# A change to a kernel

A Trainium2 kernel in raw Bass. Each change is traced through the code before it is run; then its result is given, and at the end why.

## The inputs

From the reference program:

~~~python
D_MODEL = 1024
BATCH = 1
SEQ = 512
DEPTH = 2
HEAD_DIM = 64
ATTN_HEADS = 8
ATTN_KV_HEADS = 2
ATTN_GROUP = ATTN_HEADS // ATTN_KV_HEADS
WINDOW = 128
ATTN_BLOCK = 128
ROPE_THETA = 10000.0
RET_HEADS = 4
RET_DK = 64
RET_DV = 64
RET_CHUNK = 128
GLA_HEADS = 4
GLA_DK = 32
GLA_DV = 64
GLA_CHUNK = 64
GLA_GATE_RANK = 16
GLA_GATE_NORMALIZER = 16.0
EPS = 1e-6
ATTN_W = ATTN_HEADS * HEAD_DIM
RET_W = RET_HEADS * RET_DV
GLA_W = GLA_HEADS * GLA_DV
D_MIX = ATTN_W + RET_W + GLA_W
IN_SIZES = (
    ATTN_HEADS * HEAD_DIM, ATTN_KV_HEADS * HEAD_DIM, ATTN_KV_HEADS * HEAD_DIM, ATTN_W,
    RET_HEADS * RET_DK, RET_HEADS * RET_DK, RET_HEADS * RET_DV, RET_W,
    GLA_HEADS * GLA_DK, GLA_HEADS * GLA_DK, GLA_HEADS * GLA_DV, GLA_W,
    GLA_GATE_RANK,
)
D_IN = sum(IN_SIZES)
IN_SPLITS = [int(s) for s in np.cumsum(IN_SIZES)[:-1]]
GRID_W = 64
CTX_LEN = 256
Q_BLOCK = 128
NEG_INF = -1e30
A_Q_HEADS = 8
A_KV_HEADS = 2
A_GROUP = A_Q_HEADS // A_KV_HEADS
B_HEADS = 8
def setup_inputs(seed=0):
    out = dict(first_inputs(seed))
    for name, value in second_inputs(seed + 1).items():
        if name != "x":
            out[name + "_2"] = value
    return out
def setup_inputs(seed=0):
    import zlib
    import numpy as np
    out = dict(_drawn_inputs(seed))
    spreads = {}
    factors = {'b_mod': 2.86,
     'pre_norm_gain': 3.553,
     'post_norm_gain': 6.371,
     'attn_sinks': 8.0,
     'gla_gate_b': 8.0,
     'gla_norm_gain': 8.0,
     'ev_sink_2': 8.0,
     'ev_q_norm_2': 6.237,
     'od_qk_norm_2': 8.0,
     'od_lambda_2': 8.0,
     'od_subln_2': 2.746}
    for name, (base, spread) in spreads.items():
        noise = np.random.default_rng([zlib.crc32(name.encode()), seed]).standard_normal(out[name].shape)
        drawn = base * np.exp(spread * noise) if base else spread * noise
        out[name] = __import__('jax').numpy.asarray(drawn.astype(out[name].dtype))
    for name, factor in factors.items():
        out[name] = (out[name] * factor).astype(out[name].dtype)
    return out
~~~

## The kernel

This version passes the check below. Parts that the changes do not touch are left out, as marked.

~~~python
from contextlib import ExitStack
import math
import numpy as np
import concourse.bass as bass
from concourse import mybir
F32 = mybir.dt.float32
F32R = mybir.dt.float32r
BF16 = mybir.dt.bfloat16
I32 = mybir.dt.int32
U32 = mybir.dt.uint32
ALU = mybir.AluOpType
ACT = mybir.ActivationFunctionType
AX = mybir.AxisListType.X
P = 128
D = 1024
KT = D // P
S = 512
CTX = 256
XT = S // P
CT = CTX // P
TOK = S + CTX
DEPTH = 2
EPS = 1e-6
NEG = -1e30
HALF = 512
# ... lines 26 to 36 left out
    at, cols = 0, {}
# ... lines 38 to 41 left out
STATIC_COLS, STATIC_W = _layout([("ident", P), ("ones", P)])
# ... lines 43 to 57 left out
    src, dst = np.arange(P)[:, None], np.arange(P)[None, :]
# ... lines 59 to 65 left out
    part = np.arange(P)[:, None] // 64
# ... lines 67 to 84 left out
        half = width // 4
# ... lines 86 to 91 left out
        for name, parts in (("cos", cos), ("sin", sin)):
# ... lines 93 to 96 left out
    def __init__(self, sem):
        self.sem, self.planned = sem, 0
    def plan(self, n):
        before = self.planned
        self.planned += n
        return before
class Steps:
    def __init__(self, eng, sem):
        self.eng, self.sem, self.n = eng, sem, 0
    def mark(self, ins):
        self.n += 1
        ins.then_inc(self.sem, 1)
        return self.n
    def chain(self, ins):
        self.eng.wait_ge(self.sem, self.mark(ins))
def build(nc, a, out):
    with ExitStack() as ctx:
        base = (nc.sbuf_base + 31) // 32 * 32
        room = nc.sbuf_usable_end - base
        place = [0]
        def at(name, shape, dt, offset):
            assert offset + int(np.prod(shape[1:])) * mybir.dt.size(dt) <= room, (name, offset)
            return nc.alloc_sbuf_tensor_at(name, shape, dt, offset=base + offset)
        def static(name, shape, dt=F32):
            t = at(name, shape, dt, place[0])
            place[0] += (int(np.prod(shape[1:])) * mybir.dt.size(dt) + 31) // 32 * 32
            return t
        def region(start):
            where = [start]
            def take(name, shape, dt=F32):
                t = at(name, shape, dt, where[0])
                where[0] += (int(np.prod(shape[1:])) * mybir.dt.size(dt) + 31) // 32 * 32
                return t
            take.where = where
            return take
        def signal(name):
            return Signal(ctx.enter_context(nc.semaphore(name)))
        ps = ctx.enter_context(nc.psum_tensor("ps", [P, 8, HALF], F32))
        X = static("x_tokens", [P, XT + CT, D])
        ht_at = place[0]
        HT = static("h_transposed", [P, 2, KT, TOK], F32R)
# ... lines 138 to 141 left out
        aux_at = place[0]
# ... lines 143 to 145 left out
        gate_rows = static("gate_rows", [P, 4, D])
        mod_cols = static("mod_columns", [P, 8, KT, 2])
        c_raw = static("c_raw", [P, 3, KT])
# ... lines 149 to 155 stand in the diff
        identb = static("ident_bf16", [P, P], BF16)
        window = static("window_bf16", [P, 2 * P], BF16)
        small_at, SMALL = place[0], 5696
        arena = small_at + SMALL
        ident = con[:, slice(*STATIC_COLS["ident"])]
        ones = con[:, slice(*STATIC_COLS["ones"])]
# ... lines 162 to 174 stand in the diff
        w_hi_ready, w_lo_ready, w_used = signal("w_hi_ready"), signal("w_lo_ready"), signal("w_used")
        phase_done = signal("phase_done")
        out_landed = signal("out_landed")
        dve_step, act_step, pool_step = signal("dve_step"), signal("act_step"), signal("pool_step")
        units_done = {"act": 0, "pool": 0, "pe": 0}
        phases_done = {"pe": 0, "act": 0, "dve": 0, "pool": 0}
        def phase_end(eng, name):
            phases_done[name] += 1
# ... lines 183 to 189 stand in the diff
        stream = []
        ring = {"weight": [], "mod": []}
        def ring_slot(sp, kind):
            u = len(stream)
            if u >= 4:
                before, n = stream[u - 4]
                sp.wait_ge((w_lo_ready if before == "weight" else mod_unit).sem, n + 1)
# ... lines 197 to 203 left out
        def weights_high(act, k, n):
            i = units_done["act"]
            units_done["act"] += 1
            u = ring["weight"][i]
            act.wait_ge(w_landed[u % 4].sem, 16 * (u // 4 + 1))
            if i >= 2:
                act.wait_ge(w_used.sem, i - 1)
            act.activation(w_hi[:, i % 2, 0:k * n], w_raw[:, u % 4, 0:k * n], ACT.Copy).then_inc(w_hi_ready.sem, 1)
        def weights_low(pool, k, n):
            i = units_done["pool"]
            units_done["pool"] += 1
            u = ring["weight"][i]
            pool.wait_ge(w_hi_ready.sem, i + 1)
            pool.tensor_tensor(w_lo[:, i % 2, 0:k * n], w_raw[:, u % 4, 0:k * n],
                               w_hi[:, i % 2, 0:k * n].bitcast(F32), ALU.subtract).then_inc(w_lo_ready.sem, 1)
# ... lines 219 to 228 left out
        mod_unit, mod_summed, mod_turned, mod_kept = (signal(n) for n in ("mod_unit", "mod_summed", "mod_turned", "mod_kept"))
        mod_ready = signal("mod_bias_cleared")
        turns_before = []
        class ModJob:
# ... lines 233 to 288 left out
            def turn(self, pe):
                pe.wait_ge(mod_summed.sem, self.k + 1)
                for r in range(self.turns):
                    m = self.turn0 + r
                    if m >= 2:
                        pe.wait_ge(mod_kept.sem, m - 1)
# ... lines 295 to 301 left out
                    ins.then_inc(mod_turned.sem, 1)
            def keep(self, act):
# ... lines 304 to 315 stand in the diff
                    for n, kind, gain, targets in vectors for half in range(2)]
        class Modulation:
            def __init__(self, jobs, other_loads):
                self.jobs, self.other_loads = jobs, other_loads
# ... lines 320 to 333 left out
            def scalar(self, act):
                for job in self.jobs:
# ... lines 336 to 421 stand in the diff
                    weights_high(act, 2, HALF)
# ... lines 423 to 431 left out
        class MixTransposed:
# ... lines 433 to 463 left out
            def vector(self, dve):
                for g, (kt, tiles) in enumerate(self.groups):
# ... lines 466 to 471 left out
                    ins.then_inc(ht_low.sem, 1)
# ... lines 473 to 476 left out
        acc_ready, acc_free = signal("acc_ready"), signal("acc_free")
        class Linear:
            def __init__(self, w, chunks, dst, mods=()):
                self.w, self.chunks, self.dst = w, chunks, dst
                self.mods = list(mods) + [[]] * (len(chunks) - len(mods))
                self.a0 = acc_ready.plan(sum(len(t) - 1 for _, _, t in chunks))
                self.f0 = acc_free.plan(sum(len(t) for _, _, t in chunks))
# ... lines 484 to 494 stand in the diff
                            jobs[0].load(sp, q)
# ... lines 496 to 498 left out
            def scalar(self, act):
                before = []
                for c, ((c0, n, tiles), jobs) in enumerate(zip(self.chunks, self.mods)):
                    steps = self.beside["act"].get(c, [])
                    for q in range(4):
                        if c or q >= 2:
# ... lines 505 to 510 stand in the diff
                    before = jobs
                for job in before:
                    job.keep(act)
# ... lines 514 to 523 stand in the diff
                    for q in range(4):
# ... lines 525 to 528 left out
            def tensor(self, pe):
                first = 0
                for (c0, n, tiles), jobs in zip(self.chunks, self.mods):
                    for q in range(4):
# ... lines 533 to 539 stand in the diff
                                kt = 2 * q + j
                                if first == 0 and i == 0:
                                    wait_features(pe, self.source, kt)
                                ins = matmul3(pe, ps[:, i % 6, 0:n], [HT[:, s, kt, t * P:(t + 1) * P] for s in range(2)],
                                              [w[s][:, j, :] for s in range(2)], start=(kt == 0), stop=(kt == KT - 1))
                            if q == 3 and t != tiles[-1]:
                                ins.then_inc(acc_ready.sem, 1)
                        ins.then_inc(w_used.sem, 1)
# ... lines 548 to 550 left out
                    first += len(tiles)
# ... lines 552 to 597 stand in the diff
                pass
# ... lines 599 to 602 left out
        class Attention:
            TURN_BANK, SUM_BANK = 7, 6
# ... lines 605 to 649 left out
            def wait(self, eng, s, count):
                if count > 0:
                    eng.wait_ge(s.sem, self.b[s] + count)
# ... lines 653 to 814 left out
                    ins = dve.tensor_scalar(x["dst"], sums, self.st[:, 5, r:r + 1], None, ALU.mult)
                elif x["kind"] == "gated":
                    self.wait(dve, s_norm, 2 * s + 2)
                    ins = dve.tensor_tensor(x["dst"], sums, x["other"], ALU.mult)
                else:
                    ins = dve.tensor_copy(x["dst"], sums)
# ... lines 821 to 873 left out
            def square(self, act, s):
                o = self.order[s]
                self.wait(act, s_out, s + 1)
                self.wait(act, s_squared, o)
                act.activation(self.squares[3], self.steps[s]["dst"], ACT.Square, accum_out=self.squares[0][:, o:o + 1]).then_inc(s_squared.sem, 1)
# ... lines 879 to 895 left out
        def turn(srcs):
            return [("turn", s.shape[1], i * P, s) for i, s in enumerate(srcs)]
        class Pieces:
            def __init__(self, groups, pool=None):
                self.groups, self.pool = groups, pool
                self.t0 = made.plan(len(groups))
                self.kept = []
                free = 0
                for g in groups:
                    if "mask" in g or free % 2:
                        s = kept_v
                    else:
                        s = kept_a
                    free += "mask" not in g
                    self.kept.append((s, s.plan(1) + 1))
# ... lines 911 to 942 left out
                            ins = eng.tensor_scalar(dst, src, group["scale"], None, ALU.mult)
# ... lines 944 to 956 left out
            def __init__(self, act=None, dve=None, pool=None, sp=None):
                none = lambda eng: None
                self.scalar, self.vector, self.gpsimd, self.sync = act or none, dve or none, pool or none, sp or none
# ... lines 960 to 962 left out
        f_out, f_added = signal("ffn_out_ready"), signal("ffn_out_added")
# ... lines 964 to 970 stand in the diff
                self.w_in, self.w_out, self.T = w_in, w_out, tiles
# ... lines 972 to 980 left out
                for p, part in enumerate(self.parts):
# ... lines 982 to 984 left out
                    for h in range(2):
                        u += len(part)
                        self.out_unit[p, h] = self.w0 + u
# ... lines 988 to 993 stand in the diff
                for p, part in enumerate(self.parts):
# ... lines 995 to 1017 left out
            def scalar(self, act):
                n, before = self.T * P, None
                w, k = self.segs[0][1], len(self.segs)
                for p, part in enumerate(self.parts):
                    for g in part:
# ... lines 1023 to 1029 left out
                        act.wait_ge(w_used.sem, self.gate_unit[g])
# ... lines 1031 to 1035 left out
                    for i in range(2 * len(part)):
                        weights_high(act, 2, HALF)
                        if i == 1:
                            self.split_hidden(act, before, True)
                            before = None
# ... lines 1041 to 1049 stand in the diff
                    for g in part:
                        if g:
# ... lines 1052 to 1057 left out
                        before = g
                    for i in range(2 * len(part)):
                        weights_low(pool, 2, HALF)
                        if i == 1:
# ... lines 1062 to 1068 stand in the diff
                    for g in part:
                        for _ in range(3 if len(part) == 3 else 4):
                            if units:
                                job, q = units.pop(0)
                                job.sum(dve, q)
                        self.wait(dve, f_silu, g + 1)
                        dve.wait_ge(w_used.sem, self.up_unit[g])
                        self.wait(dve, f_low, 2 * g)
                        for a in range(2):
                            view = lambda z: z[:, a, 0:n].rearrange("p (s w) -> p s w", w=w)
# ... lines 1079 to 1086 stand in the diff
                            else:
                                dve.wait_ge(w_used.sem, self.out_unit[p, h])
                            if p == 0:
                                ins = dve.tensor_copy(y, ps[:, t, :])
                            else:
# ... lines 1092 to 1097 stand in the diff
                    for g in part:
                        for what, free in ((0, f_silu), (4, f_full)):
                            for half in range(2):
                                w = weights_use(pe, 4, GROUP)
                                if half == 0:
                                    self.wait(pe, free, g if free is f_silu else 2 * g)
                                    if what and p and g == part[0] and self.mods[p - 1]:
                                        job = self.mods[p - 1][-1]
                                        pe.wait_ge(mod_kept.sem, job.turn0 + job.turns)
                                for a in range(2):
                                    for s, (c0, n) in enumerate(self.segs):
                                        bank = what + a * k + s
                                        if half == 0 and p and g == part[0] and bank < self.T:
                                            self.wait(pe, f_added, i - self.T + bank + 1)
# ... lines 1112 to 1147 left out
        take = region(arena)
# ... lines 1149 to 1154 left out
        turns = at("turns", [P, XT, 2, 64], F32, take.where[0] - 2 * XT * 2 * 64 * 4 - 640 * 4)
        angle = at("angle", [P, XT, 2, 64], F32, aux_at)
        take = region(aux_at)
# ... lines 1158 to 1187 left out
        take = region(ht_at)
# ... lines 1189 to 1197 left out
        take = region(ht_at)
# ... lines 1199 to 1207 left out
        take = region(levels_at)
# ... lines 1209 to 1214 left out
        schedule = []
# ... lines 1216 to 1223 left out
            def sp(eng):
                for dst, src in early:
                    eng.dma_start(dst, src, allow_slow_non_contiguous=True).then_inc(early_landed.sem, 16)
# ... lines 1227 to 1289 left out
            def sp(eng):
                if l:
                    sp_waits_phase(eng, barrier)
                for dst, src in small_loads:
                    eng.dma_start(dst, src, allow_slow_non_contiguous=True).then_inc(load_in.sem, 16)
# ... lines 1295 to 1313 left out
                def step(eng):
                    eng.wait_ge(sines_ready.sem, 3)
                    linear.wait_copied(eng, chunk)
                    for t in range(XT):
                        x = P1[:, t, c0:c1]
                        dve_s.chain(rotate(eng, dve_s, x, x, cos1[:, t, which], sin1[:, t, which], (c1 - c0) // 64, 1, 32, rope_tmp_one))
                return step
            def silu_columns(c0, n, chunk, t):
                def step(eng):
                    linear.wait_copied(eng, chunk)
                    x = P1[:, t, c0:c0 + n]
                    eng.activation(x, x, ACT.Silu)
# ... lines 1326 to 1476 left out
            def __init__(self):
                n = len(LEVELS)
                self.b = {s: s.plan(n) for s in (g_sub, g_ref, g_fac, g_ql, g_kl)}
                self.b[g_mm], self.b[g_cp] = g_mm.plan(n + 1), g_cp.plan(n + 1)
            def wait(self, eng, s, n):
                if n > 0:
                    eng.wait_ge(s.sem, self.b[s] + n)
# ... lines 1484 to 1545 left out
        take = region(arena)
# ... lines 1547 to 1552 left out
        take = region(ht_at)
        rope_p2 = at("rope_tmp_pool_two", [P, 64], F32, EV_END)
        latent_junk = at("latent_squares", [P, 384], F32, EV_END + 4 * 64)
        take = region(ht_at)
# ... lines 1557 to 1560 left out
        take = region(ht_at)
# ... lines 1562 to 1567 left out
        take = region(arena)
        PO = take("proj_odd", [P, XT + CT, OD_IN])
        rope_tmp_odd = take("rope_tmp_odd", [P, 640])
        take = region(ht_at)
# ... lines 1572 to 1602 left out
            def sp(eng):
                sp_waits_phase(eng, barrier)
                for dst, src in small_loads:
                    eng.dma_start(dst, src, allow_slow_non_contiguous=True).then_inc(load_in.sem, 16)
# ... lines 1607 to 1748 left out
        def layer_odd():
            g = lambda i: a["norm_g_2"][1, i]
            small_loads = [
                (con2[:, :], a["two"]),
                (qk_gain[:, :, :], a["od_qk_norm_2"][0].partition_broadcast(P)),
# ... lines 1754 to 1765 stand in the diff
                                   lambda t, c0, n: PO[:, t, c0:c0 + n], [[job] for job in jobs]))
            linear = schedule[-1]
            parts = [(t, 0, 10) if t < XT else (t, 8, 10) for t in allt]
            m0, r0 = ms_ready.plan(1), rstd_ready.plan(4)
            def lambda_sums(eng):
                eng.wait_ge(load_in.sem, loaded)
# ... lines 1772 to 1774 left out
                eng.tensor_reduce(lam_sum[:, :], lam_prod[:, :, :], AX, ALU.add).then_inc(lambda_summed.sem, 1)
# ... lines 1776 to 1790 left out
                def step(eng):
                    c = slice(15 * i, 15 * i + 15)
                    eng.wait_ge(ms_ready.sem, m0 + 1)
                    eng.tensor_tensor(headr[:, c], headms[:, c], half64[:, c], ALU.pow).then_inc(rstd_ready.sem, 1)
# ... lines 1795 to 1808 left out
            def rotate_diff(c0, chunk):
                def step(eng):
                    linear.wait_copied(eng, chunk)
                    for t in xt:
# ... lines 1813 to 1818 stand in the diff
            groups = []
# ... lines 1820 to 1855 left out
        schedule.append(Work(act=lambda eng: eng.wait_ge(x_landed.sem, 16 * XT)))
# ... lines 1857 to 1920 left out
~~~

## The check

Each version is built for the chip and then run in the instruction-level simulator with its race detector on. The run must end, and the outputs must be finite and agree with the reference within bounds. A version can fail by a data race, a semaphore race, a deadlock, NaN or inf, wrong values, a read of memory that it has not written, or a refusal by the build. The simulator fills memory that was never written with NaN and refuses most reads of bytes that still belong to an earlier tile.

## Change 1, to the kernel above

~~~diff
--- before.py
+++ after.py
@@ -149,7 +149,7 @@
         c_act = static("c_act", [P, 2, KT, 2])
         mod_bias = static("mod_bias", [P, 2, HALF])
         mod_gain = static("mod_gain", [P, HALF])
-        sumsq = static("sumsq", [P, 2, 8])
+        sumsq = static("sumsq", [P, 3, 8])
         meansq = static("meansq", [P, 2, 8])
         rstd = static("rstd", [P, 32])
         minus_half = static("minus_half", [P, 32])
@@ -162,13 +162,17 @@
         mod_acc_aux = at("mod_acc_aux", [P, 2, 2, HALF], F32, aux_at + 2 * D * 2)
         mod_acc_gates = at("mod_acc_gates", [P, 2, 2, HALF], F32, gate_rows_at)
         take = region(arena)
-        xn = take("x_normed", [P, XT + CT, D])
-        junk = take("square_junk", [P, D])
-        h_full = take("h_full", [P, 2, HALF])
+        take("y_room", [P, XT + CT, D])
+        square_junk = take("square_junk", [P, D])
+        h_full = take("h_full", [P, 4, HALF])
+        row_scales = take("row_scales", [P, XT + CT, P])
+        y_junk = take("y_square_junk", [P, HALF])
+        ffn_y_junk = at("ffn_y_square_junk", [P, HALF], F32, aux_at)
+        ffn_square_junk = at("ffn_square_junk", [P, D], F32, aux_at + D * 4)
+        ffn_row_scales = at("ffn_row_scales", [P, XT + CT, P], F32, aux_at + 2 * D * 4)
         take = region(arena)
         Y = take("y_tokens", [P, XT + CT, D])
         act_t = take("ffn_hidden", [P, 2, 6, TOK], F32R)
-        res_junk = at("residual_junk", [P, D], F32, arena + (XT + CT) * D * 4)
         dve_s = act_s = pool_s = None
         load_in = signal("inputs_landed")
         w_landed = [signal(f"w_landed{i}") for i in range(4)]
@@ -183,7 +187,9 @@
             eng.drain().then_inc(phase_done.sem, 1)
             eng.wait_ge(phase_done.sem, 4 * phases_done[name])
         def flows(phase):
-            return isinstance(phase, (NormTransposed, MixTransposed)) or isinstance(phase, FirstWeights) or (isinstance(phase, Residual) and not phase.last)
+            if isinstance(phase, (Linear, FeedForward)):
+                return phase.residual is not None
+            return isinstance(phase, (NormTransposed, MixTransposed, FirstWeights)) or (isinstance(phase, Residual) and not phase.last)
         def sp_waits_phase(sp, n):
             assert not (n and flows(schedule[n - 1]))
             sp.wait_ge(phase_done.sem, 4 * sum(not flows(p) for p in schedule[:n]))
@@ -304,12 +310,14 @@
                 for r in range(self.turns):
                     m = self.turn0 + r
                     act.wait_ge(mod_turned.sem, m + 1)
+                    root = 1.0 if self.kind == "shift" else D ** 0.5
                     if self.kind == "gate":
-                        ins = act.activation(gate_rows[:, self.targets[r], self.half * HALF:(self.half + 1) * HALF], ps[:, 6 + m % 2, :], ACT.Copy)
+                        ins = act.activation(gate_rows[:, self.targets[r], self.half * HALF:(self.half + 1) * HALF], ps[:, 6 + m % 2, :],
+                                             ACT.Copy, scale=root)
                     else:
                         n = len(self.conds)
                         ins = act.activation(mod_cols[:, self.targets[0], 4 * self.half:4 * self.half + 4, 0:n].rearrange("p j r -> p r j"),
-                                             ps[:, 6 + m % 2, 0:4 * n].rearrange("p (r j) -> p r j", j=4), ACT.Copy)
+                                             ps[:, 6 + m % 2, 0:4 * n].rearrange("p (r j) -> p r j", j=4), ACT.Copy, scale=root)
                     ins.then_inc(mod_kept.sem, 1)
         def mod_jobs(w, bias, vectors, conds, acc):
             return [ModJob(w, bias, kind, gain, conds, targets, half, n * D + half * HALF, acc)
@@ -336,86 +344,127 @@
                     job.keep(act)
             def gpsimd(self, pool):
                 pass
-        sq_ready, ms_ready, rstd_ready, xn_ready = (signal(n) for n in ("squares_ready", "meansq_ready", "rstd_ready", "xn_ready"))
+        sq_ready, ms_ready, rstd_ready, scales_ready = (signal(n) for n in ("squares_ready", "meansq_ready", "rstd_ready", "row_scales_ready"))
         ht_turned, ht_high, ht_full, ht_low = (signal(n) for n in ("ht_turned", "ht_high", "ht_full", "ht_low"))
+        ht_turned_ctx = signal("ht_turned_ctx")
         def wait_features(pe, source, kt):
             pe.wait_ge(ht_low.sem, source.g0 + (kt + 1) * len(source.groups) // KT)
         def wait_bank(pe, source, bank):
             if bank in source.bank_done:
                 pe.wait_ge(source.bank_signal.sem, source.bank_done[bank])
-        x_added = signal("x_added")
-        def row_rstd(pool, which, t, squares):
-            pool.wait_ge(sq_ready.sem, squares)
-            ms = meansq[:, which, t:t + 1]
-            pool_s.chain(pool.tensor_scalar(ms, sumsq[:, which, t:t + 1], 1.0 / D, EPS, ALU.mult, ALU.add))
-            pool.tensor_tensor(rstd[:, 8 * which + t:8 * which + t + 1], ms, minus_half[:, 0:1], ALU.pow).then_inc(rstd_ready.sem, 1)
+        x_added, y_squared, y_rstd = signal("x_added"), signal("y_squared"), signal("y_rstd_ready")
         class NormTransposed:
-            def __init__(self, with_ctx, shift, scale, prime, sp=None):
-                self.prime, self.sp = prime, sp
-                self.before = schedule[-1]
-                self.added = self.before.x0 if isinstance(self.before, Residual) else None
+            def __init__(self, with_ctx, shift, scale, prime):
+                self.prime = prime
+                self.host, self.added, self.ahead = None, None, []
                 self.T = XT + (CT if with_ctx else 0)
+                self.order = list(range(self.T))
+                if isinstance(schedule[-1], Residual):
+                    before = schedule[-1]
+                    before.norm, self.host, self.added = self, before.host, before
+                    self.ahead = list(range(before.T, self.T))
+                    self.order = self.ahead + list(range(before.T))
+                ffn = isinstance(self.host, FeedForward)
+                self.junk, self.diag = (ffn_square_junk, ffn_row_scales) if ffn else (square_junk, row_scales)
+                self.place = {t: i for i, t in enumerate(self.order)}
                 self.shift, self.scale = shift, scale
                 self.q0, self.r0 = sq_ready.plan(self.T), rstd_ready.plan(self.T)
-                self.x0 = xn_ready.plan(self.T)
+                self.x0 = scales_ready.plan(self.T)
                 kinds = [(0, range(0, XT)), (1, range(XT, XT + CT))][:1 + with_ctx]
                 self.groups = [(kt, r, tiles) for kt in range(KT) for r, tiles in kinds]
-                self.t0 = ht_turned.plan(len(self.groups))
+                self.t0, self.tc0 = ht_turned.plan(KT), ht_turned_ctx.plan(KT * with_ctx)
                 self.g0 = ht_low.plan(len(self.groups))
                 self.h0 = ht_high.plan(len(self.groups))
                 self.f0 = ht_full.plan(len(self.groups))
-                self.bank_signal = ht_full
-                self.bank_done = {b: self.f0 + len(self.groups) - 8 + b + 1 for b in range(8)}
+                if with_ctx:
+                    x_banks, ctx_banks = [4, 5, 7, 0, 2, 3, 4, 5], [6, 6, 1, 1, 6, 6, 7, 7]
+                    self.spot = {(kt, 0): (x_banks[kt], 0) for kt in range(KT)}
+                    self.spot.update({(kt, 1): (ctx_banks[kt], kt % 2 * CT * P) for kt in range(KT)})
+                else:
+                    self.spot = {(kt, 0): (kt, 0) for kt in range(KT)}
+                self.bank_signal, self.bank_done = ht_full, {}
+                for g, (kt, r, tiles) in enumerate(self.groups):
+                    self.bank_done[self.spot[kt, r][0]] = self.f0 + g + 1
+            def square(self, act, t):
+                if self.added is not None and t not in self.ahead:
+                    act.wait_ge(x_added.sem, self.added.x0 + t + 1)
+                i = self.place[t]
+                if i:
+                    act.wait_ge(sq_ready.sem, self.q0 + i)
+                act.activation(self.junk[:, :], X[:, t, :], ACT.Square, accum_out=sumsq[:, 2, t:t + 1]).then_inc(sq_ready.sem, 1)
+            def factor(self, pool, t):
+                pool.wait_ge(sq_ready.sem, self.q0 + self.place[t] + 1)
+                ms = meansq[:, 1, t:t + 1]
+                pool_s.chain(pool.tensor_scalar(ms, sumsq[:, 2, t:t + 1], D * EPS, None, ALU.add))
+                pool.tensor_tensor(rstd[:, 8 + t:9 + t], ms, minus_half[:, 0:1], ALU.pow).then_inc(rstd_ready.sem, 1)
+            def diagonal(self, act, t):
+                act.wait_ge(rstd_ready.sem, self.r0 + self.place[t] + 1)
+                act.activation(self.diag[:, t, :], ident, ACT.Copy, scale=rstd[:, 8 + t:9 + t]).then_inc(scales_ready.sem, 1)
             def scalar(self, act):
-                for _ in range(2):
-                    weights_high(act, *self.prime)
-                for step in range(self.T + 1):
-                    t = step
-                    if t < self.T:
-                        if self.added is not None and t < self.before.T:
-                            act.wait_ge(x_added.sem, self.added + t + 1)
-                        act.wait_ge(sq_ready.sem, self.q0 + t)
-                        act.activation(junk[:, :], X[:, t, :], ACT.Square, accum_out=sumsq[:, 1, t:t + 1]).then_inc(sq_ready.sem, 1)
-                    t = step - 1
-                    if t >= 0:
-                        act.wait_ge(rstd_ready.sem, self.r0 + t + 1)
-                        act.activation(xn[:, t, :], X[:, t, :], ACT.Copy, scale=rstd[:, 8 + t:9 + t]).then_inc(xn_ready.sem, 1)
+                if self.added is None:
+                    for step in range(self.T + 1):
+                        if step < self.T:
+                            self.square(act, step)
+                        if step == self.T:
+                            weights_high(act, *self.prime)
+                        if step:
+                            self.diagonal(act, step - 1)
+                weights_high(act, *self.prime)
                 for g, (kt, r, tiles) in enumerate(self.groups):
                     n = len(tiles) * P
                     act.wait_ge(ht_full.sem, self.f0 + g + 1)
-                    act.activation(HT[:, 0, kt, tiles[0] * P:tiles[0] * P + n], h_full[:, g % 2, 0:n], ACT.Copy).then_inc(ht_high.sem, 1)
+                    act.activation(HT[:, 0, kt, tiles[0] * P:tiles[0] * P + n], h_full[:, g % 4, 0:n], ACT.Copy).then_inc(ht_high.sem, 1)
             def vector(self, dve):
                 for g, (kt, r, tiles) in enumerate(self.groups):
                     n = len(tiles) * P
-                    dve.wait_ge(ht_turned.sem, self.t0 + g + 1)
-                    if g >= 2:
-                        dve.wait_ge(ht_low.sem, self.g0 + g - 1)
-                    dve.tensor_scalar(h_full[:, g % 2, 0:n], ps[:, g % 8, 0:n], mod_cols[:, self.scale, kt, r:r + 1],
+                    bank, c0 = self.spot[kt, r]
+                    dve.wait_ge((ht_turned_ctx if r else ht_turned).sem, (self.tc0 if r else self.t0) + kt + 1)
+                    if g >= 4:
+                        dve.wait_ge(ht_low.sem, self.g0 + g - 3)
+                    dve.tensor_scalar(h_full[:, g % 4, 0:n], ps[:, bank, c0:c0 + n], mod_cols[:, self.scale, kt, r:r + 1],
                                       mod_cols[:, self.shift, kt, r:r + 1], ALU.mult, ALU.add).then_inc(ht_full.sem, 1)
             def gpsimd(self, pool):
-                weights_low(pool, *self.prime)
-                for t in range(self.T):
-                    row_rstd(pool, 1, t, self.q0 + t + 1)
+                if self.added is None:
+                    for t in range(self.T):
+                        self.factor(pool, t)
                 weights_low(pool, *self.prime)
                 for g, (kt, r, tiles) in enumerate(self.groups):
+                    if g == 2 * len(self.groups) // KT:
+                        weights_low(pool, *self.prime)
                     n = len(tiles) * P
                     hi = HT[:, 0, kt, tiles[0] * P:tiles[0] * P + n]
                     pool.wait_ge(ht_full.sem, self.f0 + g + 1)
                     pool.wait_ge(ht_high.sem, self.h0 + g + 1)
-                    pool.tensor_tensor(HT[:, 1, kt, tiles[0] * P:tiles[0] * P + n], h_full[:, g % 2, 0:n], hi.bitcast(F32),
+                    pool.tensor_tensor(HT[:, 1, kt, tiles[0] * P:tiles[0] * P + n], h_full[:, g % 4, 0:n], hi.bitcast(F32),
                                        ALU.subtract).then_inc(ht_low.sem, 1)
+            def turn(self, pe, t, kts, first, last):
+                pe.wait_ge(scales_ready.sem, self.x0 + self.place[t] + 1)
+                r = int(t >= XT)
+                for kt in kts:
+                    bank, c0 = self.spot[kt, r]
+                    if first:
+                        first(bank)
+                    col = c0 + (t - (XT if r else 0)) * P
+                    ins = pe.matmul(ps[:, bank, col:col + P], X[:, t, kt * P:(kt + 1) * P], self.diag[:, t, :], start=True, stop=True)
+                    if last:
+                        ins.then_inc((ht_turned_ctx if r else ht_turned).sem, 1)
             def tensor(self, pe):
-                for g, (kt, r, tiles) in enumerate(self.groups):
-                    if g >= 8:
-                        pe.wait_ge(ht_full.sem, self.f0 + g - 7)
-                    for i, t in enumerate(tiles):
-                        if kt == 0:
-                            pe.wait_ge(xn_ready.sem, self.x0 + t + 1)
-                        ins = pe.transpose(ps[:, g % 8, i * P:(i + 1) * P], xn[:, t, kt * P:(kt + 1) * P], ident)
-                    ins.then_inc(ht_turned.sem, 1)
+                free = lambda bank: self.host.bank_free(pe, bank) if self.host is not None else None
+                xt, ct = list(range(XT)), list(range(XT, self.T))
+                if not ct:
+                    for t in xt:
+                        self.turn(pe, t, range(KT), free if t == 0 else None, t == xt[-1])
+                    return
+                for tiles, kts in sorted(((xt, range(6)), (ct, range(4))), key=lambda z: self.place[z[0][0]]):
+                    for t in tiles:
+                        self.turn(pe, t, kts, free if t == tiles[0] else None, t == tiles[-1])
+                full = lambda kt, r: pe.wait_ge(ht_full.sem, self.f0 + 2 * kt + r + 1)
+                for tiles, kts, read in ((xt, (6,), [(0, 0)]), (xt, (7,), [(1, 0)]), (ct, (4, 5), [(0, 1), (1, 1)]), (ct, (6, 7), [(2, 0)])):
+                    full(*read[-1])
+                    for t in tiles:
+                        self.turn(pe, t, kts, None, t == tiles[-1])
             def sync(self, sp):
-                if self.sp:
-                    self.sp(sp)
+                pass
         class FirstWeights:
             def scalar(self, act):
                 for _ in range(2):
@@ -484,11 +533,27 @@
                 self.w0 = w_used.plan(4 * len(chunks))
                 self.residual = None
                 self.source = schedule[-1]
-                self.beside = {"dve": {}, "act": {}, "pool": {}}
+                self.beside = {"dve": {}, "act": {}, "pool": {}, "sp": {}}
+            def wait_sums(self, eng, c, i):
+                if i < len(self.chunks[c][2]) - 1:
+                    eng.wait_ge(acc_ready.sem, self.a0 + sum(len(t) - 1 for _, _, t in self.chunks[:c]) + i + 1)
+                else:
+                    eng.wait_ge(w_used.sem, self.w0 + 4 * (c + 1))
+            def bank_free(self, pe, bank):
+                n = sum(len(t) for _, _, t in self.chunks)
+                if bank < 6:
+                    i = max(i for i in range(n) if i % 6 == bank) if bank < n else None
+                    if i is not None:
+                        pe.wait_ge(y_squared.sem, self.residual.y0 + i + 1)
+                elif any(self.mods):
+                    job = [job for jobs in self.mods for job in jobs][-1]
+                    pe.wait_ge(mod_kept.sem, job.turn0 + job.turns)
             def wait_copied(self, eng, c):
                 eng.wait_ge(acc_free.sem, self.f0 + sum(len(t) for _, _, t in self.chunks[:c + 1]))
             def sync(self, sp):
-                for (c0, n, tiles), jobs in zip(self.chunks, self.mods):
+                for c, ((c0, n, tiles), jobs) in enumerate(zip(self.chunks, self.mods)):
+                    for step in self.beside["sp"].get(c, []):
+                        step(sp)
                     for q in range(4):
                         weights_load(sp, self.w[q * 256:(q + 1) * 256, c0:c0 + n], 2, n)
                         if len(jobs) == 1:
@@ -505,6 +570,10 @@
                             weights_high(act, 2, n)
                         if q < len(steps):
                             steps[q](act)
+                        if q == 0 and c and self.residual:
+                            for t in tiles:
+                                act.wait_ge(acc_free.sem, self.f0 + t + 1)
+                                self.residual.square(act, 0, t, ps[:, t % 6, 0:n])
                         if q == 1:
                             for job in before:
                                 job.keep(act)
@@ -514,10 +583,10 @@
                 for step in self.beside["act"].get(len(self.chunks), []):
                     step(act)
                 if self.residual:
-                    T = self.residual.T
-                    for t in range(T):
-                        act.wait_ge(acc_free.sem, self.f0 + T + t + 1)
-                        self.residual.square(act, t, res_junk[:, :])
+                    def sums(t):
+                        act.wait_ge(acc_free.sem, self.f0 + self.residual.T + t + 1)
+                        return ps[:, (self.residual.T + t) % 6, :]
+                    self.residual.scalar_tail(act, sums)
             def gpsimd(self, pool):
                 for c, (c0, n, tiles) in enumerate(self.chunks):
                     steps = self.beside["pool"].get(c, [])
@@ -533,7 +602,10 @@
                         w = weights_use(pe, 2, n)
                         for i, t in enumerate(tiles, first):
                             if q == 0 and i >= 6:
-                                pe.wait_ge(acc_free.sem, self.f0 + i - 5)
+                                if self.residual:
+                                    pe.wait_ge(y_squared.sem, self.residual.y0 + i - 5)
+                                else:
+                                    pe.wait_ge(acc_free.sem, self.f0 + i - 5)
                             elif q == 0:
                                 wait_bank(pe, self.source, i)
                             for j in range(2):
@@ -552,46 +624,85 @@
                     for job in jobs:
                         job.turn(pe)
             def vector(self, dve):
-                i = ready = 0
+                i = 0
                 for c, ((c0, n, tiles), jobs) in enumerate(zip(self.chunks, self.mods)):
                     for job in jobs:
                         for q in range(4):
                             job.sum(dve, q)
                     for step in self.beside["dve"].get(c, []):
                         step(dve)
-                    for t in tiles:
-                        if t != tiles[-1]:
-                            ready += 1
-                            dve.wait_ge(acc_ready.sem, self.a0 + ready)
+                    if self.residual:
+                        def gated(t, c=c, c0=c0, n=n):
+                            self.wait_sums(dve, c, t)
+                            gate = gate_rows[:, self.residual.gates[t], c0:c0 + n]
+                            dve.tensor_tensor(self.dst(t, c0, n), ps[:, (c * self.residual.T + t) % 6, 0:n], gate, ALU.mult).then_inc(acc_free.sem, 1)
+                        if c:
+                            self.residual.vector_tail(dve, gated)
                         else:
-                            dve.wait_ge(w_used.sem, self.w0 + 4 * (c + 1))
+                            for t in tiles:
+                                gated(t)
+                        continue
+                    for j, t in enumerate(tiles):
+                        self.wait_sums(dve, c, j)
                         dve.tensor_copy(self.dst(t, c0, n), ps[:, i % 6, 0:n]).then_inc(acc_free.sem, 1)
                         i += 1
-        y_gated = signal("y_gated")
         class Residual:
             def __init__(self, gates, last=False):
-                self.gates, self.T, self.last = gates, len(gates), last
-                self.q0, self.r0, self.x0 = sq_ready.plan(self.T), rstd_ready.plan(self.T), x_added.plan(self.T)
-                self.y0 = y_gated.plan(self.T)
-                schedule[-1].residual = self
-            def square(self, act, t, junk):
-                if t:
-                    act.wait_ge(sq_ready.sem, self.q0 + t)
-                act.activation(junk, Y[:, t, :], ACT.Square, accum_out=sumsq[:, 0, t:t + 1]).then_inc(sq_ready.sem, 1)
+                self.gates, self.T, self.last, self.norm = gates, len(gates), last, None
+                self.host = schedule[-1]
+                self.host.residual = self
+                self.junk = ffn_y_junk if isinstance(self.host, FeedForward) else y_junk
+                self.y0, self.x0 = y_squared.plan(2 * self.T), x_added.plan(self.T)
+                self.r0 = y_rstd.plan(self.T)
+            def square(self, act, half, t, src):
+                i = half * self.T + t
+                if i:
+                    act.wait_ge(y_squared.sem, self.y0 + i)
+                act.activation(self.junk[:, :], src, ACT.Square, accum_out=sumsq[:, half, t:t + 1]).then_inc(y_squared.sem, 1)
+            def factor(self, pool, t):
+                pool.wait_ge(y_squared.sem, self.y0 + self.T + t + 1)
+                ms = meansq[:, 0, t:t + 1]
+                pool_s.chain(pool.tensor_scalar(ms, sumsq[:, 0, t:t + 1], sumsq[:, 1, t:t + 1], D * EPS, ALU.add, ALU.add))
+                pool.tensor_tensor(rstd[:, t:t + 1], ms, minus_half[:, 0:1], ALU.pow).then_inc(y_rstd.sem, 1)
+            def add(self, dve, t):
+                dve.wait_ge(y_rstd.sem, self.r0 + t + 1)
+                dve.scalar_tensor_tensor(out=X[:, t, :], in0=Y[:, t, :], scalar=rstd[:, t:t + 1], in1=X[:, t, :],
+                                         op0=ALU.mult, op1=ALU.add).then_inc(x_added.sem, 1)
+            def vector_tail(self, dve, second_half, gate=None):
+                for step in range(self.T + 1):
+                    if step < self.T:
+                        second_half(step)
+                    if step:
+                        if gate:
+                            gate(step - 1)
+                        self.add(dve, step - 1)
+            def scalar_tail(self, act, second_half):
+                norm = self.norm
+                for t in norm.ahead if norm else []:
+                    norm.square(act, t)
+                for step in range(self.T + 2):
+                    if step < self.T:
+                        self.square(act, 1, step, second_half(step))
+                    if norm and step == 0:
+                        for t in norm.ahead:
+                            norm.diagonal(act, t)
+                    if norm and step == self.T:
+                        weights_high(act, *norm.prime)
+                    if norm and 0 <= step - 1 < self.T:
+                        norm.square(act, step - 1)
+                    if norm and step >= 2:
+                        norm.diagonal(act, step - 2)
             def gpsimd(self, pool):
-                for t in range(self.T):
-                    row_rstd(pool, 0, t, self.q0 + t + 1)
+                norm = self.norm
+                for t in norm.ahead if norm else []:
+                    norm.factor(pool, t)
+                for step in range(self.T + 1):
+                    if step < self.T:
+                        self.factor(pool, step)
+                    if norm and step:
+                        norm.factor(pool, step - 1)
             def vector(self, dve):
-                for step in range(self.T + 1):
-                    t = step
-                    if t < self.T:
-                        dve.tensor_tensor(Y[:, t, :], Y[:, t, :], gate_rows[:, self.gates[t], :], ALU.mult).then_inc(y_gated.sem, 1)
-                    t = step - 1
-                    if t >= 0:
-                        dve.wait_ge(y_gated.sem, self.y0 + t + 1)
-                        dve.wait_ge(rstd_ready.sem, self.r0 + t + 1)
-                        dve.scalar_tensor_tensor(out=X[:, t, :], in0=Y[:, t, :], scalar=rstd[:, t:t + 1], in1=X[:, t, :],
-                                                 op0=ALU.mult, op1=ALU.add).then_inc(x_added.sem, 1)
+                pass
             def tensor(self, pe):
                 pass
             def scalar(self, act):
@@ -964,7 +1075,6 @@
         GROUP = 256
         GROUPS = FFN // GROUP
         silu_t = at("ffn_silu", [P, 2, TOK], F32, aux_at)
-        ffn_junk = at("ffn_square_junk", [P, D], F32, aux_at + D * 4)
         full_t = at("ffn_full", [P, 2, TOK], F32, aux_at + 2 * TOK * 4)
         class FeedForward:
             def __init__(self, w_in, w_out, tiles, mods=((), (), (), ())):
@@ -988,6 +1098,12 @@
             def wait(self, eng, s, n):
                 if n > 0:
                     eng.wait_ge(s.sem, self.b[s] + n)
+            def bank_free(self, pe, bank):
+                if bank < self.T:
+                    self.wait(pe, f_added, (2 * len(self.parts) - 1) * self.T + bank + 1)
+                elif self.mods[-1]:
+                    job = self.mods[-1][-1]
+                    pe.wait_ge(mod_kept.sem, job.turn0 + job.turns)
             def mod_units(self, p):
                 return [(job, q) for job in self.mods[p] for q in range(4)]
             def sync(self, sp):
@@ -1041,9 +1157,14 @@
                         if i == len(part) + 1:
                             for job in self.mods[p]:
                                 job.keep(act)
+                last = (2 * len(self.parts) - 2) * self.T
                 for t in range(self.T):
-                    self.wait(act, f_added, (2 * len(self.parts) - 1) * self.T + t + 1)
-                    self.residual.square(act, t, ffn_junk[:, :])
+                    self.wait(act, f_added, last + t + 1)
+                    self.residual.square(act, 0, t, Y[:, t, 0:HALF])
+                def sums(t):
+                    self.wait(act, f_added, last + self.T + t + 1)
+                    return Y[:, t, HALF:D]
+                self.residual.scalar_tail(act, sums)
             def gpsimd(self, pool):
                 before = None
                 for part in self.parts:
@@ -1062,7 +1183,7 @@
                             self.split_hidden(pool, before, False)
                             before = None
             def vector(self, dve):
-                w, k, i = self.segs[0][1], len(self.segs), 0
+                w, k = self.segs[0][1], len(self.segs)
                 n = self.T * P
                 for p, part in enumerate(self.parts):
                     units = self.mod_units(p)
@@ -1079,8 +1200,8 @@
                             dve.tensor_tensor(view(full_t), ps[:, 4 + a * k:4 + (a + 1) * k, 0:w], view(silu_t), ALU.mult)\
                                .then_inc(f_full.sem, 1)
                     for h in range(2):
-                        for t in range(self.T):
-                            i += 1
+                        def add(t, p=p, h=h):
+                            i = (2 * p + h) * self.T + t + 1
                             y = Y[:, t, h * HALF:(h + 1) * HALF]
                             if t < self.T - 1:
                                 self.wait(dve, f_out, i - (2 * p + h))
@@ -1092,6 +1213,18 @@
                                 self.wait(dve, f_added, i - 2 * self.T)
                                 ins = dve.tensor_tensor(y, y, ps[:, t, :], ALU.add)
                             ins.then_inc(f_added.sem, 1)
+                        def gate(t, h=h):
+                            z = slice(h * HALF, (h + 1) * HALF)
+                            dve.wait_ge(y_squared.sem, self.residual.y0 + h * self.T + t + 1)
+                            dve.tensor_tensor(Y[:, t, z], Y[:, t, z], gate_rows[:, self.residual.gates[t], z], ALU.mult)
+                        if part is self.parts[-1] and h:
+                            self.residual.vector_tail(dve, add, gate)
+                            continue
+                        for t in range(self.T):
+                            add(t)
+                        if part is self.parts[-1]:
+                            for t in range(self.T):
+                                gate(t)
             def tensor(self, pe):
                 k, i = len(self.segs), 0
                 for p, part in enumerate(self.parts):
@@ -1754,12 +1887,12 @@
                 (lam_in[:, :, :], a["od_lambda_2"][0].partition_broadcast(P)),
                 (sub_gain[:, :], a["od_subln_2"][0].rearrange("(p o) -> p o", o=1)),
             ]
-            barrier, loaded = len(schedule) - 1, load_in.plan(16 * len(small_loads)) + 16 * len(small_loads)
+            before, loaded = schedule[-1], load_in.plan(16 * len(small_loads)) + 16 * len(small_loads)
             def sp(eng):
-                sp_waits_phase(eng, barrier)
+                eng.wait_ge(x_added.sem, before.x0 + before.T)
                 for dst, src in small_loads:
                     eng.dma_start(dst, src, allow_slow_non_contiguous=True).then_inc(load_in.sem, 16)
-            schedule.append(NormTransposed(True, 4, 5, (2, HALF), sp))
+            schedule.append(NormTransposed(True, 4, 5, (2, HALF)))
             allt, xt = range(XT + CT), range(XT)
             jobs = mods_two(1, [(2, "gate", g(1), [0]), (5, "gate", g(3), [2])], 1)
             schedule.append(Linear(a["od_w_in_2"][0], [(0, 512, xt), (512, 256, allt), (768, 512, xt), (1280, 512, allt), (1792, 512, allt)],
@@ -1813,6 +1946,7 @@
                         x = PO[:, t, c0:c0 + HALF]
                         dve_s.chain(rotate(eng, dve_s, x, x, *tables(64, t), 8, 2, 16, rope_tmp_odd))
                 return step
+            linear.beside["sp"] = {1: [sp]}
             linear.beside["act"] = {2: [lambda_exp]}
             linear.beside["dve"] = {1: [lambda_sums], 2: [head_squares], 3: [lambda_total, rotate_diff(768, 2)], 4: [norm_heads, rotate_diff(1280, 3)]}
             linear.beside["pool"] = {3: [head_rstd(i) for i in range(4)]}
~~~

### Trace

1. Hunks in order.
- `sumsq` gains a third row: 2 for the norm, 0 and 1 for the two halves of y.
- The arena drops `xn`. It holds `y_room`, `square_junk`, a four-slot `h_full`, `row_scales` and `y_junk`; three ffn scratch views go into the aux area, and `res_junk` goes.
- `flows` now covers a Linear or FeedForward that has a residual.
- `keep` scales gates and columns by `D ** 0.5`.
- NormTransposed turns X with a diagonal matmul. It has a bank table `spot`, new signals `scales_ready` and `ht_turned_ctx`, and work moved into the residual's tail.
- Linear gates straight out of PSUM, squares from PSUM, and gains an "sp" step list.
- Residual loses `y_gated`. It squares halves under `y_squared`, factors under `y_rstd`, and adds inside the host's vector code.
- FeedForward gets `bank_free`, `gate` and the tails.
- The odd layer moves its small loads to Linear chunk 1 on SP.

2. Scaling. The old rstd is (sum/D + EPS)^-0.5. The new one is (sum + D*EPS)^-0.5, smaller by sqrt(D). `root` multiplies the gates and scale columns by sqrt(D) and leaves shifts at 1. If the kept scale column includes its one-plus term and gain (the line is left out), the products agree. The pool's `tensor_scalar` takes `sumsq[:, 1, t:t + 1]` as a [P, 1] fp32 scalar and an immediate, which is legal.

3. Diagonal matmul. `pe.matmul(ps[...], X[:, t, kt*P:...], self.diag[:, t, :])` gives X.T times diag(rstd), which is the scaled transpose, with M = N = 128 and all operands fp32. The diagonal is written by ACT with `scales_ready`, and `turn` waits `x0 + place[t] + 1`. For a six-tile norm after a four-tile residual, the order is 4,5,0,1,2,3, and ACT emits the diagonals in that order. The counts match.

4. Linear tail. Take T = 6. Chunk 0 has i = 0..5 in banks 0..5. `gated` increments acc_free; ACT waits `f0 + t + 1`, squares the bank and increments y_squared. PE for i = 6 waits y_squared `y0 + 1`, so both readers of bank 0 are done. In chunk 1, DVE step 1 runs gated(1) then add(0). The add waits y_rstd `r0 + 1`; the pool raised that after y_squared `y0 + 7`, which ACT raised after acc_free `f0 + 7`, the completion of gated(0). Is the DVE write of Y ordered with the DVE read? Yes, through ACT and Pool. For a Linear host the chain that `y_gated` supplied still exists.

5. Can that tail deadlock? ACT reaches `weights_high(act, *norm.prime)` at step T, needing from PE only earlier work. PE needs the diagonals, which ACT emits at steps 2 and later after x_added; DVE's adds need only Pool's factors. Pool runs factor(step) and then norm.factor(step - 1), whose square ACT issues at that same step - 1 + 1. No cycle appears in the printed lines.

6. FeedForward tail, with the same question. In the last part with h = 1, `vector_tail(dve, add, gate)` gives add(0); add(1), gate(0), Residual.add(0); add(2), gate(1), Residual.add(1); and so on. `gate(t)` waits y_squared `y0 + T + t + 1` and runs `dve.tensor_tensor(Y[:, t, z], Y[:, t, z], gate_rows[...], ALU.mult)`. It has no `then_inc` and no chain. The next DVE instruction is `scalar_tensor_tensor(... in0=Y[:, t, :] ...)`, behind `dve.wait_ge(y_rstd.sem, r0 + t + 1)`.

7. What does y_rstd prove? `factor` waits `y_squared >= y0 + T + t + 1`, which is the very condition that releases the gate. So y_rstd follows ACT's square, a predecessor of the gate, and not the gate. Does another wait close it? y_squared for t + 1 follows f_added of the plain add(t + 1), issued before gate(t). None names the gate's completion. For t = 0, gate(0) writes Y[:, 0, 512:1024], and Residual.add(0) reads columns 0..1023 with nothing waiting for that write.

8. Does the queue supply the order? The Trainium skill's VectorE page says the pipeline DRAIN is not a data-visibility fence: a same-engine read after write without a semaphore was measured stale at the tail of the written tile. The removed block held exactly this wait: gate with `.then_inc(y_gated.sem, 1)` and `dve.wait_ge(y_gated.sem, self.y0 + t + 1)` before the add. The first-half gates have no increment either, though they lie further back. The suspicion stays open and becomes a finding: a DVE read after write on Y, in every feed-forward phase and on every schedule.

9. Norm bank table with context. `ctx_banks` puts kt 0 and 1 both in bank 6, at columns 0 and 256. On tile 5, PE writes kt 0 and increments ht_turned_ctx, then writes kt 1 into bank 6. DVE group 1 waits only `tc0 + 1`, so it may read bank 6 while PE writes it, if group 0 is already done. With ctx turned first, group 0 cannot be ready until later x tiles, so PE is past kt 1. With x first (`added is None`, or a six-tile residual), group 0 is released before the context tiles are turned. The Trainium skill's PSUM page says two engines on one bank and quadrant collide even at disjoint columns. This is a second possible conflict, depending on timing. Bank 1 (kt 2, 3) and the later pair (4, 5) have the same shape.

10. Aux scratch. `ffn_row_scales` spans 8192..11264 over full_t (6144..12288). It is written only after f_added of the last part's first half, and PE consumed the hidden split before that; closed.

11. Odd loads. `sp` waits `x_added >= before.x0 + before.T`, and lambda_sums on DVE waits `load_in >= loaded` at chunk 1. SP issues the loads ahead of chunk 1's weights, so no cycle arises. Where con2 lies is left out.

12. Weighing. The gate-to-add pair in FeedForward is unordered on every run, and the removed y_gated wait is what ordered it. The shared context banks are a second, schedule-dependent conflict of the same class. No build refusal or deadlock was found. The forecast is that the race detector reports Y (or, earlier, bank 6) before values are compared.

Verdict before the run: it fails with a data race (chance of passing: 12 in 100).

### Result

The version failed with a data race.

~~~text
PsumBankConflict: PSUM bank conflict (core 0): DVE READ(ps) and the earlier PE WRITE(ps) both use PSUM bank 6, partitions 0-31, and nothing orders them: the earlier instruction is PE instruction #2710 and engine DVE is only synchronized with PE instructions through #2709.
Prior Instruction I-4418 :  PE Matmult out=[dt.float32@ps_set+3456:[[4096, 128], [1, 128]]] in=[dt.float32@row_scales_73_set+640:[[768, 128], [1, 128]], dt.float32@x_tokens_49_set+5760:[[6144, 128], [1, 128]]] start_tensor_calc=True stop_tensor_calc=True tile_size=(128, 128) tile_position=(0, 0)  update:S[ht_turned_ctx]++1
Current Instruction I-19131 : DVE TensorScalarPtr wait:S[ht_low]>=38 out=[dt.float32@h_full_72_set+512:[[2048, 128], [1, 256]]] in=[dt.float32@ps_set+3072:[[4096, 128], [1, 256]], dt.float32@mod_columns_57_set+25:[[128, 128], [1, 1]], dt.float32@mod_columns_57_set+9:[[128, 128], [1, 1]]] op0=AluOpType.mult reverse0=False op1=AluOpType.add reverse1=False apply_transpose=False is_tensor_scalar_addr=False is_scalar_tensor_tensor=False is_tensor_tensor_scan=False negate_second_output=False  update:S[ht_full]++1
~~~

## Trying a fix

Step 9 found it: PE #2710 writes kt 5 of tile 5 at ps+3456, in bank 6. DVE reads kt 4 at ps+3072, `mod_columns` 25 and 9, knowing only #2709, because it waits `tc0 + kt + 1`. Each context pair needs its odd kt's count. Steps 6 to 8's missing gate order is mended too.

~~~diff
--- before.py
+++ after.py
@@ -419,5 +419,5 @@
                     n = len(tiles) * P
                     bank, c0 = self.spot[kt, r]
-                    dve.wait_ge((ht_turned_ctx if r else ht_turned).sem, (self.tc0 if r else self.t0) + kt + 1)
+                    dve.wait_ge((ht_turned_ctx if r else ht_turned).sem, self.tc0 + (kt | 1) + 1 if r else self.t0 + kt + 1)
                     if g >= 4:
                         dve.wait_ge(ht_low.sem, self.g0 + g - 3)
@@ -1217,5 +1217,5 @@
                             z = slice(h * HALF, (h + 1) * HALF)
                             dve.wait_ge(y_squared.sem, self.residual.y0 + h * self.T + t + 1)
-                            dve.tensor_tensor(Y[:, t, z], Y[:, t, z], gate_rows[:, self.residual.gates[t], z], ALU.mult)
+                            dve_s.chain(dve.tensor_tensor(Y[:, t, z], Y[:, t, z], gate_rows[:, self.residual.gates[t], z], ALU.mult))
                         if part is self.parts[-1] and h:
                             self.residual.vector_tail(dve, add, gate)
~~~

Waiting for count 2, 4, 6 or 8 puts both writes of a context pair before either read. PE writes each pair in one batch, and no wait between its two members depends on the withheld read, so no cycle arises. The chain completes each feed-forward gate before the add, and its count is kept by `dve_s`. Scratch placement in left-out lines, or another fault after this early stop, remains the main risk. Chance of passing: 70 in 100.

The patched version passed the check.

The run confirms that the two hunks together pass the check; the patched version was not run on a chip. The wait for the odd kt cures the bank conflict for all four context pairs, (6, 7) in bank 7 included, and keeps the shared banks. It gives up reading the even kt while PE writes the odd one. The gate hunk was not tested alone; its chain also holds first-half gates, which later waits already ordered.

## Why change 1 failed

The rule is in the message and the Trainium skill's PSUM page: TensorE writing and VectorE reading one bank and quadrant at once collide, even at disjoint columns. Before the change each group had a bank to itself until DVE had read it, `ps[:, g % 8, ...]`, so one count covered the whole bank. The `full(...)` waits make PE wait for DVE, not the reverse. A chip could raise `PSUM_COLLISION` and return wrong data (not run).

The trace in hindsight. The outcome was right, but the fault ranked first was another: steps 6 to 8 put the gate-to-add read of Y ahead. Step 9 reached the mechanism that the run reported.

Step 12 is false in "a second, schedule-dependent conflict": pair (4, 5) is always turned after the first x batch, so nothing orders it in any turn order. Step 9's "depending on timing" holds for the physical overlap only. Pair (6, 7), both in bank 7, was missed.

No run shows the Y fault: the first stopped at the bank conflict, and the patched version closes both at once. The code bears steps 6 to 8 out, since no wait names the second-half gate's completion before the add. Step 2 rested on a left-out line, as it said.

To carry over. When a change packs two separately signalled matmul groups into one PSUM bank, check that each reader on another engine is ordered, before or after, with every matmul write to that bank in the quadrants it reads, not just with the writes to its own columns.
